# Gated-linear-attention phase: decay products moved from the Vector engine to GpSimd, TensorE pair loop reordered, and the output projection split so its non-GLA half runs early

A Trainium2 kernel in raw Bass, reviewed for correctness before it was run.

## The reference

~~~python
import jax, jax.numpy as jnp
from jax import lax
import numpy as np
D_MODEL = 1024
BATCH = 1
SEQ = 128
DEPTH = 2
DEC_BATCH = 1
DEC_SEQ = 128
PAST_LEN = 128
GRID_W = 64
GLA_HEADS = 4
GLA_DK = 64
GLA_DV = 128
GLA_KEY = GLA_HEADS * GLA_DK
GLA_VAL = GLA_HEADS * GLA_DV
GLA_GATE_RANK = 16
GLA_GATE_NORM = 16.0
GLA_CHUNK = 64
CONV_CH = 256
CONV_WIDTH = 31
NA_HEADS = 4
NA_HD = 64
NA_DIM = NA_HEADS * NA_HD
NA_WIN_ROWS = 8
NA_WIN_COLS = 16
NA_QBLOCK = 16
NA_KBLOCK = NA_QBLOCK + NA_WIN_COLS
MIX_WIDTH = GLA_VAL + CONV_CH + NA_DIM
IN_SPLITS = (GLA_KEY, GLA_KEY, GLA_VAL, GLA_VAL, 2 * GLA_GATE_RANK, 2 * CONV_CH, NA_DIM, NA_DIM, NA_DIM)
IN_WIDTH = 2 * GLA_KEY + 2 * GLA_VAL + 2 * GLA_GATE_RANK + 2 * CONV_CH + 3 * NA_DIM
N_EXPERTS = 64
TOP_K = 8
N_GROUPS = 8
TOPK_GROUPS = 4
EXPERT_DIM = 256
SHARED_DIM = 256
ROUTED_SCALE = 2.5
MOE_BLOCK = 128
EPS = 1e-6
kernel_name = 'hybrid_gla_conv_natten_moe_diffusion_step'
def rms_norm(x, g):
    xf = x.astype(jnp.float32)
    y = xf * lax.rsqrt(jnp.mean(xf * xf, axis=-1, keepdims=True) + EPS)
    return (y * g.astype(jnp.float32)).astype(x.dtype)
def layer_norm(x, g, b):
    xf = x.astype(jnp.float32)
    xc = xf - jnp.mean(xf, axis=-1, keepdims=True)
    y = xc * lax.rsqrt(jnp.mean(xc * xc, axis=-1, keepdims=True) + EPS)
    return (y * g.astype(jnp.float32) + b.astype(jnp.float32)).astype(x.dtype)
def to_heads(t, n_heads):
    b, n, w = t.shape
    return t.reshape(b, n, n_heads, w // n_heads).transpose(0, 2, 1, 3)
def from_heads(t):
    b, h, n, d = t.shape
    return t.transpose(0, 2, 1, 3).reshape(b, n, h * d)
def ada_mod(cvec, w_ada, b_ada):
    m = jax.nn.silu(cvec) @ w_ada + b_ada
    return jnp.split(m[..., None, :], 6, axis=-1)
def gla_chunked(q, k, v, log_a, s0):
    b, h, n, dk = q.shape
    dv = v.shape[-1]
    nc = n // GLA_CHUNK
    q = q.reshape(b, h, nc, GLA_CHUNK, dk)
    k = k.reshape(b, h, nc, GLA_CHUNK, dk)
    v = v.reshape(b, h, nc, GLA_CHUNK, dv)
    bc = jnp.cumsum(log_a.reshape(b, h, nc, GLA_CHUNK, dk), axis=3)
    causal = np.tril(np.ones((GLA_CHUNK, GLA_CHUNK), dtype=bool))[:, :, None]
    diff = bc[:, :, :, :, None, :] - bc[:, :, :, None, :, :]
    decay = jnp.exp(jnp.where(causal, diff, -jnp.inf))
    attn = jnp.sum(q[:, :, :, :, None, :] * k[:, :, :, None, :, :] * decay, axis=-1)
    o_intra = jnp.einsum('bhnij,bhnjv->bhniv', attn, v)
    b_last = bc[:, :, :, -1:, :]
    u = jnp.einsum('bhncd,bhncv->bhndv', k * jnp.exp(b_last - bc), v)
    g = jnp.exp(b_last[:, :, :, 0, :])
    def step(s, inp):
        g_n, u_n = inp
        return g_n[..., None] * s + u_n, s
    s_fin, s_prev = lax.scan(step, s0, (jnp.moveaxis(g, 2, 0), jnp.moveaxis(u, 2, 0)))
    s_prev = jnp.moveaxis(s_prev, 0, 2)
    o_inter = jnp.einsum('bhncd,bhndv->bhncv', q * jnp.exp(bc), s_prev)
    return (o_intra + o_inter).reshape(b, h, n, dv), s_fin
def gla_mixer(gq, gk, gv, gg, glr, w_gk, b_gk, out_norm, s0):
    f32 = jnp.float32
    b, n, _ = gq.shape
    q = to_heads(gq, GLA_HEADS).astype(f32) * GLA_DK ** -0.5
    k = to_heads(gk, GLA_HEADS).astype(f32)
    v = to_heads(gv, GLA_HEADS).astype(f32)
    lr = glr.reshape(b, n, 2, GLA_GATE_RANK).astype(f32)
    z = jnp.einsum('bnsr,srk->bnsk', lr, w_gk.astype(f32)) + b_gk.astype(f32)
    log_a = jax.nn.log_sigmoid(z) / GLA_GATE_NORM
    la_f = to_heads(log_a[:, :, 0], GLA_HEADS)
    la_b = to_heads(log_a[:, :, 1], GLA_HEADS)
    s0 = s0.astype(f32)
    o_f, s_f = gla_chunked(q, k, v, la_f, s0[:, 0])
    flip = lambda t: jnp.flip(t, axis=2)
    o_b, s_b = gla_chunked(flip(q), flip(k), flip(v), flip(la_b), s0[:, 1])
    o = rms_norm(o_f + flip(o_b), out_norm)
    out = from_heads(o) * jax.nn.silu(gg.astype(f32))
    return out.astype(gq.dtype), jnp.stack([s_f, s_b], axis=1).astype(gq.dtype)
def conv_module(a, dw_w, dw_b, ln_g, ln_b, w_pw):
    h = a[..., :CONV_CH] * jax.nn.sigmoid(a[..., CONV_CH:])
    pad = CONV_WIDTH // 2
    h = lax.conv_general_dilated(h, dw_w[:, None, :], window_strides=(1,), padding=[(pad, pad)],
                                 dimension_numbers=('NWC', 'WIO', 'NWC'), feature_group_count=CONV_CH) + dw_b
    h = jax.nn.silu(layer_norm(h, ln_g, ln_b))
    return h @ w_pw
def attend_dense(q, k, v):
    s = jnp.einsum('bhnd,bhld->bhnl', q, k).astype(jnp.float32) * NA_HD ** -0.5
    p = jax.nn.softmax(s, axis=-1).astype(v.dtype)
    return jnp.einsum('bhnl,bhld->bhnd', p, v)
def neighborhood_attention(q, k, v, k_ctx, v_ctx, rpb):
    b, nh, n, d = q.shape
    rows = n // GRID_W
    kr = min(NA_WIN_ROWS, rows)
    nb = GRID_W // NA_QBLOCK
    kw = kr * NA_KBLOCK
    r = np.arange(rows)
    key_rows = np.clip(r - kr // 2, 0, rows - kr)[:, None] + np.arange(kr)[None, :]
    blk = np.arange(nb)
    key_cols = np.clip(blk * NA_QBLOCK - NA_WIN_COLS // 2, 0, GRID_W - NA_KBLOCK)[:, None] + np.arange(NA_KBLOCK)[None, :]
    kidx = (key_rows[:, None, :, None] * GRID_W + key_cols[None, :, None, :]).reshape(rows, nb, kw)
    kg = k[:, :, kidx]
    vg = v[:, :, kidx]
    q_cols = blk[:, None] * NA_QBLOCK + np.arange(NA_QBLOCK)[None, :]
    win_start = np.clip(q_cols - NA_WIN_COLS // 2, 0, GRID_W - NA_WIN_COLS)
    kc = key_cols[:, None, :]
    in_win = (kc >= win_start[:, :, None]) & (kc < win_start[:, :, None] + NA_WIN_COLS)
    mask = np.broadcast_to(in_win[:, :, None, :], (nb, NA_QBLOCK, kr, NA_KBLOCK)).reshape(nb, NA_QBLOCK, kw)
    row_off = key_rows - r[:, None] + NA_WIN_ROWS - 1
    col_off = np.clip(kc - q_cols[:, :, None] + NA_WIN_COLS - 1, 0, 2 * NA_WIN_COLS - 2)
    bias = rpb[:, row_off[:, :, None, None, None], col_off[None, None, :, :, :]]
    bias = bias.transpose(0, 1, 3, 4, 2, 5).reshape(nh, rows, nb, NA_QBLOCK, kw).astype(jnp.float32)
    scale = NA_HD ** -0.5
    qb = q.reshape(b, nh, rows, nb, NA_QBLOCK, d)
    s_loc = jnp.einsum('bhrnqd,bhrnkd->bhrnqk', qb, kg).astype(jnp.float32) * scale + bias[None]
    s_loc = jnp.where(mask, s_loc, -jnp.inf)
    s_ctx = jnp.einsum('bhrnqd,bhld->bhrnql', qb, k_ctx).astype(jnp.float32) * scale
    p = jax.nn.softmax(jnp.concatenate([s_loc, s_ctx], axis=-1), axis=-1).astype(v.dtype)
    o = (jnp.einsum('bhrnqk,bhrnkd->bhrnqd', p[..., :kw], vg)
         + jnp.einsum('bhrnql,bhld->bhrnqd', p[..., kw:], v_ctx))
    return o.reshape(b, nh, n, d)
def moe(h, router_w, router_bias, w_gate, w_up, w_down, sh_gate, sh_up, sh_down):
    b, n, d = h.shape
    per_group = N_EXPERTS // N_GROUPS
    def block(t):
        scores = jax.nn.sigmoid((t @ router_w).astype(jnp.float32))
        biased = scores + router_bias.astype(jnp.float32)
        grp_score = jnp.sum(lax.top_k(biased.reshape(-1, N_GROUPS, per_group), 2)[0], axis=-1)
        top_grp = lax.top_k(grp_score, TOPK_GROUPS)[1]
        grp_keep = jnp.sum(jax.nn.one_hot(top_grp, N_GROUPS, dtype=jnp.float32), axis=1) > 0
        masked = jnp.where(jnp.repeat(grp_keep, per_group, axis=-1), biased, -jnp.inf)
        top_e = lax.top_k(masked, TOP_K)[1]
        sel = jnp.take_along_axis(scores, top_e, axis=-1)
        wts = sel / jnp.sum(sel, axis=-1, keepdims=True) * ROUTED_SCALE
        gate = jnp.einsum('tk,tke->te', wts, jax.nn.one_hot(top_e, N_EXPERTS, dtype=jnp.float32)).astype(t.dtype)
        act = jax.nn.silu(jnp.einsum('td,edf->tef', t, w_gate)) * jnp.einsum('td,edf->tef', t, w_up)
        routed = jnp.einsum('tef,efd->td', act * gate[:, :, None], w_down)
        shared = (jax.nn.silu(t @ sh_gate) * (t @ sh_up)) @ sh_down
        return routed + shared
    y = lax.map(block, h.reshape(-1, MOE_BLOCK, d))
    return y.reshape(b, n, d)
def trunk_layer(x, cvec, lw, gla_s0, k_ctx, v_ctx):
    sh1, sc1, g1, sh2, sc2, g2 = ada_mod(cvec, lw['w_ada'], lw['b_ada'])
    h = rms_norm(x, lw['norm_mix']) * (1 + sc1) + sh1
    split_points = [int(s) for s in np.cumsum(IN_SPLITS)[:-1]]
    gq, gk, gv, gg, glr, conv_in, nq, nk, nv = jnp.split(h @ lw['w_in'], split_points, axis=-1)
    gla_o, gla_state = gla_mixer(gq, gk, gv, gg, glr, lw['gla_w_gate'], lw['gla_b_gate'], lw['gla_out_norm'], gla_s0)
    conv_o = conv_module(conv_in, lw['conv_dw'], lw['conv_dw_b'], lw['conv_ln_g'], lw['conv_ln_b'], lw['conv_pw'])
    q = rms_norm(to_heads(nq, NA_HEADS), lw['na_q_norm'])
    k = rms_norm(to_heads(nk, NA_HEADS), lw['na_k_norm'])
    v = to_heads(nv, NA_HEADS)
    if k_ctx is None:
        na = attend_dense(q, k, v)
    else:
        na = neighborhood_attention(q, k, v, k_ctx, v_ctx, lw['na_rpb'])
    mix = jnp.concatenate([gla_o, conv_o, from_heads(na)], axis=-1) @ lw['w_out']
    x = x + g1 * mix
    h = rms_norm(x, lw['norm_ffn']) * (1 + sc2) + sh2
    x = x + g2 * moe(h, lw['router_w'], lw['router_bias'], lw['exp_w_gate'], lw['exp_w_up'], lw['exp_w_down'],
                     lw['sh_w_gate'], lw['sh_w_up'], lw['sh_w_down'])
    return x, gla_state, k, v
def setup_inputs(seed: int = 0) -> dict:
    key = jax.random.key(seed)
    keys = iter(jax.random.split(key, 40))
    def rnd(shape, scale):
        return jax.random.normal(next(keys), shape, jnp.float32) * scale
    L = DEPTH
    return {
        'x_prompt': rnd((BATCH, SEQ, D_MODEL), 1.0),
        'x_sample': rnd((DEC_BATCH, DEC_SEQ, D_MODEL), 1.0),
        'state_gla': rnd((DEC_BATCH, DEPTH, 2, GLA_HEADS, GLA_DK, GLA_DV), 0.3),
        'cache_na_k': rnd((DEC_BATCH, DEPTH, NA_HEADS, PAST_LEN, NA_HD), 1.0),
        'cache_na_v': rnd((DEC_BATCH, DEPTH, NA_HEADS, PAST_LEN, NA_HD), 1.0),
        'c': rnd((DEC_BATCH, D_MODEL), 1.0),
        'c_ctx': rnd((D_MODEL,), 1.0),
        'w_ada': rnd((L, D_MODEL, 6 * D_MODEL), 0.5 * D_MODEL ** -0.5),
        'b_ada': rnd((L, 6 * D_MODEL), 0.01),
        'norm_mix': 1.0 + rnd((L, D_MODEL), 0.01),
        'norm_ffn': 1.0 + rnd((L, D_MODEL), 0.01),
        'w_in': rnd((L, D_MODEL, IN_WIDTH), D_MODEL ** -0.5),
        'gla_w_gate': rnd((L, 2, GLA_GATE_RANK, GLA_KEY), GLA_GATE_RANK ** -0.5),
        'gla_b_gate': rnd((L, 2, GLA_KEY), 0.1),
        'gla_out_norm': 1.0 + rnd((L, GLA_DV), 0.01),
        'conv_dw': rnd((L, CONV_WIDTH, CONV_CH), CONV_WIDTH ** -0.5),
        'conv_dw_b': rnd((L, CONV_CH), 0.01),
        'conv_ln_g': 1.0 + rnd((L, CONV_CH), 0.01),
        'conv_ln_b': rnd((L, CONV_CH), 0.01),
        'conv_pw': rnd((L, CONV_CH, CONV_CH), CONV_CH ** -0.5),
        'na_q_norm': 1.0 + rnd((L, NA_HD), 0.01),
        'na_k_norm': 1.0 + rnd((L, NA_HD), 0.01),
        'na_rpb': rnd((L, NA_HEADS, 2 * NA_WIN_ROWS - 1, 2 * NA_WIN_COLS - 1), 0.1),
        'w_out': rnd((L, MIX_WIDTH, D_MODEL), MIX_WIDTH ** -0.5),
        'router_w': rnd((L, D_MODEL, N_EXPERTS), D_MODEL ** -0.5),
        'router_bias': rnd((L, N_EXPERTS), 0.01),
        'exp_w_gate': rnd((L, N_EXPERTS, D_MODEL, EXPERT_DIM), D_MODEL ** -0.5),
        'exp_w_up': rnd((L, N_EXPERTS, D_MODEL, EXPERT_DIM), D_MODEL ** -0.5),
        'exp_w_down': rnd((L, N_EXPERTS, EXPERT_DIM, D_MODEL), EXPERT_DIM ** -0.5),
        'sh_w_gate': rnd((L, D_MODEL, SHARED_DIM), D_MODEL ** -0.5),
        'sh_w_up': rnd((L, D_MODEL, SHARED_DIM), D_MODEL ** -0.5),
        'sh_w_down': rnd((L, SHARED_DIM, D_MODEL), SHARED_DIM ** -0.5),
    }
def reference(x_prompt, x_sample, state_gla, cache_na_k, cache_na_v, c, c_ctx, w_ada, b_ada, norm_mix, norm_ffn,
              w_in, gla_w_gate, gla_b_gate, gla_out_norm, conv_dw, conv_dw_b, conv_ln_g, conv_ln_b, conv_pw,
              na_q_norm, na_k_norm, na_rpb, w_out, router_w, router_bias, exp_w_gate, exp_w_up, exp_w_down,
              sh_w_gate, sh_w_up, sh_w_down):
    y_prompt = x_prompt
    y_sample = x_sample
    gla_states, ctx_keys, ctx_vals = [], [], []
    zero_state = jnp.zeros((x_prompt.shape[0], 2, GLA_HEADS, GLA_DK, GLA_DV), x_prompt.dtype)
    for l in range(DEPTH):
        lw = dict(w_ada=w_ada[l], b_ada=b_ada[l], norm_mix=norm_mix[l], norm_ffn=norm_ffn[l], w_in=w_in[l],
                  gla_w_gate=gla_w_gate[l], gla_b_gate=gla_b_gate[l], gla_out_norm=gla_out_norm[l],
                  conv_dw=conv_dw[l], conv_dw_b=conv_dw_b[l], conv_ln_g=conv_ln_g[l], conv_ln_b=conv_ln_b[l],
                  conv_pw=conv_pw[l], na_q_norm=na_q_norm[l], na_k_norm=na_k_norm[l], na_rpb=na_rpb[l],
                  w_out=w_out[l], router_w=router_w[l], router_bias=router_bias[l], exp_w_gate=exp_w_gate[l],
                  exp_w_up=exp_w_up[l], exp_w_down=exp_w_down[l], sh_w_gate=sh_w_gate[l], sh_w_up=sh_w_up[l],
                  sh_w_down=sh_w_down[l])
        y_prompt, s_l, k_l, v_l = trunk_layer(y_prompt, c_ctx, lw, zero_state, None, None)
        gla_states.append(s_l)
        ctx_keys.append(k_l)
        ctx_vals.append(v_l)
        y_sample, _, _, _ = trunk_layer(y_sample, c, lw, state_gla[:, l], cache_na_k[:, l], cache_na_v[:, l])
    new_state_gla = jnp.stack(gla_states, axis=1)
    new_cache_na_k = jnp.stack(ctx_keys, axis=1)
    new_cache_na_v = jnp.stack(ctx_vals, axis=1)
    return (y_prompt, y_sample, new_state_gla, new_cache_na_k, new_cache_na_v)
_drawn_inputs = setup_inputs
def setup_inputs(seed=0):
    import zlib
    import numpy as np
    out = dict(_drawn_inputs(seed))
    spreads = {}
    factors = {'state_gla': 16.096,
     'norm_mix': 2.793,
     'gla_out_norm': 17.209,
     'conv_dw_b': 8.201,
     'conv_ln_g': 76.699,
     'conv_ln_b': 87.179,
     'na_q_norm': 8.0,
     'na_k_norm': 21.453,
     'na_rpb': 37.144,
     'cache_na_k': 8.0,
     'cache_na_v': 8.0,
     'norm_ffn': 5.349}
    for name, (base, spread) in spreads.items():
        noise = np.random.default_rng([zlib.crc32(name.encode()), seed]).standard_normal(out[name].shape)
        drawn = base * np.exp(spread * noise) if base else spread * noise
        out[name] = __import__('jax').numpy.asarray(drawn.astype(out[name].dtype))
    for name, factor in factors.items():
        out[name] = (out[name] * factor).astype(out[name].dtype)
    return out
~~~

## The kernel before

This version passed the check below.

Parts that the change does not touch are left out, as marked.

~~~python
import concourse.bass as bass
from concourse import mybir
F32 = mybir.dt.float32
BF16 = mybir.dt.bfloat16
ALU = mybir.AluOpType
ACT = mybir.ActivationFunctionType
AX = mybir.AxisListType
P = 128
D = 1024
KT = D // P
DEPTH = 2
STREAMS = 2
HEADS = 4
DK = 64
DV = 128
PAIRS = HEADS // 2
RANK = 16
CONV_CH = 256
TAPS = 31
HALO = TAPS // 2
GRID_W = 64
WIN_ROWS = 8
WIN_COLS = 16
RPB_COLS = 2 * WIN_COLS - 1
RPB_HEAD = (2 * WIN_ROWS - 1) * RPB_COLS
IN_WIDTH = 2848
EXPERTS = 64
GROUPS = 8
PER_GROUP = EXPERTS // GROUPS
TOP_K = 8
TOP_GROUPS = 4
FF = 256
ROUTED_SCALE = 2.5
EPS = 1e-6
LEVELS = 7
NEVER = -1e30
SLOTS = 4
SLOT = 3 * KT * FF
ADA_CHUNKS = 12
ADA_FIRST = 4
IN_CHUNKS = [(1536, 544), (0, 512), (512, 512), (2080, 768), (1024, 512)]
OUT_CHUNKS = 2
PRE_SLOTS = 3
C_ADA = len(IN_CHUNKS)
C_OUT = C_ADA + ADA_CHUNKS
C_SH = C_OUT + OUT_CHUNKS
PRE = C_SH + 1
ADA_LATER = ADA_CHUNKS - ADA_FIRST
ADA_EARLY = 5
ADA_GLA = 9
UNITS_IN = [(0, 0, 2 * RANK, True, None)] + [(0, 2 * RANK + P * j, P, True, None) for j in range(4)]
# ... lines 52 to 55 left out
LAST_UNIT = [max(u for u, unit in enumerate(UNITS_IN) if unit[0] == c) for c in range(len(IN_CHUNKS))]
PROJ_BANKS = (2, 3, 6, 7)
STORES = 4
CAP = (96, 32)
FIRST = (0, CAP[0])
TILES = ((0, 64, 0), (64, 32, 0), (96, 32, 1))
SKEW = CAP[0] // CAP[1]
PASSES = STREAMS * P // CAP[1]
EPAIRS = EXPERTS // 2
TURN = SLOTS // 2
R_DW, R_DWB, R_LNG, R_LNB, R_ON, R_QN, R_KN, R_END = 0, 31, 32, 33, 34, 35, 36, 37
SIGNALS = """x_loaded c_loaded const_set const_step c_sig c_step first_in0 first_in1
# ... lines 68 to 86 left out
def build(nc, A):
    def sb(name, shape, dt=F32):
        return nc.alloc_sbuf_tensor(name, shape, dt)
    s = {name: nc.alloc_semaphore(name) for name in SIGNALS}
# ... lines 91 to 160 left out
    E = h[:, :, :].rearrange("p s (l n) -> p s l n", n=P)
    X = hT[:, :, :].rearrange("p k n -> p (k n)").rearrange("p (b l n) -> p b l n", b=2, n=P)
# ... lines 163 to 177 left out
    G = [tmf[:, 128 * b:128 * (b + 1)].bitcast(BF16).rearrange("p (s n) -> p s n", s=STREAMS)
         for b in range(3)]
    S = [tmf[:, 384 + 256 * b:384 + 256 * (b + 1)].rearrange("p (s n) -> p s n", s=STREAMS)
# ... lines 181 to 201 left out
    ps = nc.alloc_psum_tensor("ps", [P, 8, 512], F32)
    def bank(b, lo=0, hi=512):
        return ps[:, b, lo:hi]
    def ada_product(w, out):
# ... lines 206 to 209 left out
        return last
    def ada_weights(slot):
        return ring[:, slot, 0:KT * 512].rearrange("p (k n) -> p k n", k=KT)
    def ada_columns(which, n):
# ... lines 214 to 219 left out
    CONSTANTS = ((cs, 0.0), (ident, 0.0), (flip, 0.0), (pick, 0.0), (mf, 1.0), (mb, 1.0), (suf, 1.0), (maskf, 1.0),
# ... lines 221 to 223 left out
    with nc.Block() as block:
        @block.gpsimd
        def _(pool):
            count = [0]
            def step(ins):
                count[0] += 1
                ins.then_inc(s["const_step"], 1)
            def steps_done():
                pool.wait_ge(s["const_step"], count[0])
            def keep(view, cond, fill, base, pattern, mult):
                step(nc.gpsimd.affine_select(out=view, in_=view, compare_op=cond, fill=fill, base=base,
# ... lines 235 to 242 left out
            number(expert_no[:], [[0, EXPERTS]], mult=1)
            def halves(lv):
                w = P >> (lv + 1)
                return ([t[:, lv, :].rearrange("p (b a r) -> p b a r", a=2, r=w)[:, :, a, :]
                         for t in (mf, mb, maskf, maskb)] for a in range(2))
            pool.wait_ge(s["const_set"], len(CONSTANTS))
            keep(ident[:], ALU.not_equal, 1.0, 0, [[-1, P]], 1)
            keep(flip[:], ALU.not_equal, 1.0, -(P - 1), [[1, P]], 1)
# ... lines 251 to 299 left out
        def _(sp):
            sp.dma_start(craw[:, 0, 0, :], A["c_ctx"].rearrange("(p k) -> p k", k=KT)).then_inc(s["c_loaded"], 16)
            sp.dma_start(craw[:, 0, 1, :], A["c"][0].rearrange("(p k) -> p k", k=KT)).then_inc(s["c_loaded"], 16)
            for n in range(ADA_FIRST):
                sp.dma_start(ada_weights(n), ada_columns(0, n)).then_inc(first_in[n], 16)
            for st, name in ((0, "x_prompt"), (1, "x_sample")):
                sp.dma_start(x[:, st, :], A[name][0]).then_inc(s["x_loaded"], 16)
            sp.wait_ge(s["x_loaded"], 32)
        @block.tensor
        def _(pe):
            pe.wait_ge(s["c_step"], 1)
            for n in range(ADA_FIRST):
                pe.wait_ge(first_in[n], 16)
                ada_product(ada_weights(n), ps[:, n, 0:P]).then_inc(s["first_done"], 1)
        @block.scalar
        def _(act):
# ... lines 316 to 331 left out
    def dma_in(eng, out, in_, sem):
        eng.dma_start(out, in_).then_inc(sem, 16)
    def pre_slot(n):
        return n % PRE_SLOTS
    def pre_loaded(eng, n):
        eng.wait_ge(chunk_in[pre_slot(n)], 16 * (n // PRE_SLOTS + 1))
    def load_gate_up(eng, slot, weights, sem):
        for j, w in enumerate(weights):
# ... lines 340 to 348 left out
    def chunk_used(eng, n):
# ... lines 350 to 353 left out
        elif n < C_SH:
            eng.wait_ge(s["mix_shown"], 2 * (n - C_OUT + 1))
        else:
            eng.wait_ge(s["sh_done"], STREAMS)
    chunk_in = [s["chunk_in0"], s["chunk_in1"], s["chunk_in2"]]
    expert_in = [s["expert_in0"], s["expert_in1"], s["expert_in2"], s["expert_in3"]]
    N_SMALL, N_VEC, N_ATTN = 18, 8, 2 * HEADS + 2
# ... lines 361 to 363 left out
    with nc.Block() as block:
        @block.sync
        def _(sp):
# ... lines 367 to 422 left out
            for k in range(SLOTS):
# ... lines 424 to 427 left out
                else:
                    sp.wait_ge(s["st_kept"], 1)
                    sp.wait_ge(s["go_ready"], STREAMS)
                    sp.wait_ge(s["stored"], 16 * STORES * (layer + 1))
# ... lines 432 to 456 left out
        def rsqrt_act(act, link, k, v, r0):
            act.wait_ge(s["var_ready"], k + 1)
            link(nc.scalar.activation(r0, v, ACT.Ln))
            nc.scalar.activation(r0, r0, ACT.Exp, scale=-0.5).then_inc(s["root_ready"], 1)
        def numbers(k, part):
            at, n = ((0, 2), (10, 2), (20, 16), (100, 4), (120, 4), (140, 2))[k]
            return sm[:, at + n * part:at + n * (part + 1)]
        N_IN, N_CONV, N_QK, N_GLA, N_FFN = 0, 1, 2, 3, 5
        conv_mean = sm[:, 150:152]
# ... lines 466 to 468 left out
        def ada_bank(m):
            return bank(m % 2 if m < ADA_EARLY else 4 + m % 2 if m < ADA_GLA else 5, 0, P)
        @block.tensor
        def _(pe):
            mm = nc.tensor.matmul
            def show(n, st, b):
                for c in range(4):
                    last = mm(bank(b, P * c, P * (c + 1)), pick[:, c, st, :], ada[:, n, :], start=True, stop=True)
                return last
            def modulation(k):
                for st in range(STREAMS):
# ... lines 480 to 484 left out
            def turn_h(k):
                for st in range(STREAMS):
                    pe.wait_ge(s["h_ready"], STREAMS * k + st + 1)
                    ht = h[:, st, :].rearrange("t (p k) -> t k p", k=KT)
                    for kt in range(KT):
                        last = nc.tensor.transpose(bank(4 * st + kt // 4, P * (kt % 4), P * (kt % 4 + 1)),
                                                   ht[:, kt, :], ident[:])
                    last.then_inc(s["hT_shown"], 1)
            def ada_step(m):
                pre_loaded(pe, C_ADA + m)
                if m == 0:
                    pe.wait_ge(s["la_ready"], STREAMS)
                elif m == ADA_EARLY + 1:
                    pe.wait_ge(s["cat_conv"], 1)
                elif m > ADA_GLA:
                    pe.wait_ge(s["ada_kept"], m)
                elif m != ADA_EARLY and m > 1:
                    pe.wait_ge(s["ada_kept"], m - 1)
                ada_product(ada_weights(pre_slot(C_ADA + m)), ada_bank(m)).then_inc(s["ada_done"], 1)
            modulation(0)
            turn_h(0)
# ... lines 506 to 512 left out
            for u, (c, c0, w, by_channel, st) in enumerate(UNITS_IN):
                if u == 0 or UNITS_IN[u - 1][0] != c:
                    pre_loaded(pe, c)
                if u >= len(PROJ_BANKS):
                    pe.wait_ge(s["proj_kept"], u - len(PROJ_BANKS) + 1)
                cw = IN_CHUNKS[c][1]
                wt = ring[:, pre_slot(c), 0:KT * cw].rearrange("p (k n) -> p k n", k=KT)[:, :, c0:c0 + w]
                b = PROJ_BANKS[u % len(PROJ_BANKS)]
                for kt in range(KT):
                    if by_channel:
                        last = mm(ps[0:w, b, 0:STREAMS * P], wt[:, kt, :], hT[:, kt, :],
                                  start=(kt == 0), stop=(kt == KT - 1))
                    else:
                        last = mm(bank(b, 0, w), hT[:, kt, P * st:P * (st + 1)], wt[:, kt, :],
                                  start=(kt == 0), stop=(kt == KT - 1))
                last.then_inc(s["proj_done"], 1)
                if u == 4:
# ... lines 530 to 588 left out
            pe.wait_ge(s["ada_kept"], ADA_EARLY)
            blocks = [(p0[:, i, :]) for i in range(HEADS)]
            blocks += [p1[:, i, P * j:P * (j + 1)] for i in range(HEADS) for j in range(2)]
            for i, block_in in enumerate(blocks):
                last = nc.tensor.transpose(bank(i // 4, P * (i % 4), P * (i % 4 + 1)), block_in, ident[:])
# ... lines 594 to 596 left out
            for e in range(2):
                for a in range(PAIRS):
                    hh, i = 2 * a + e, 2 * e + a
                    c0 = 2 * HEADS * DK + DK * hh
                    out = ps[DK * e:DK * (e + 1), 3, :]
                    mm(out[:, 256 * a:256 * a + P], nax[:, 0, c0:c0 + DK], pT[:, i, :], start=True, stop=True)
                    out1 = out[:, 256 * a + P:256 * (a + 1)]
                    mm(out1, nax[:, 1, c0:c0 + DK], pT[:, HEADS + 2 * i, :], start=True, stop=False)
                    last = mm(out1, kvc[:, 1, DK * hh:DK * (hh + 1)], pT[:, HEADS + 2 * i + 1, :],
                              start=False, stop=True)
            last.then_inc(s["pv_shown"], 1)
            def decays(g):
                st, a, dr = g // 4, g // 2 % 2, g % 2
                if g:
                    pe.wait_ge(s["E_ready"], g)
                m = (mf, mb)[dr]
                for b in range(2):
                    last = mm(bank(b), la[:, st, dr, P * a:P * (a + 1)],
                              m[:, 4 * b:4 * (b + 1), :].rearrange("p l n -> p (l n)"), start=True, stop=True)
                last.then_inc(s["decay_shown"], 1)
            def pairs(g):
                st, a, dr = g // 4, g // 2 % 2, g % 2
                pe.wait_ge(s["X_ready"], g + 1)
                for e in range(2):
                    if g:
                        pe.wait_ge(s["masked"], 2 * (g - 1) + e + 1)
                    r = slice(DK * e, DK * (e + 1))
                    for lv in range(LEVELS + (dr == 0)):
                        out = bank((2, 6)[e] + lv // 4, P * (lv % 4), P * (lv % 4 + 1))
                        if lv < LEVELS:
                            last = mm(out, X[r, dr, lv, :], X[r, dr, lv, :], start=True, stop=True)
                        else:
                            last = mm(out, kT[r, a, P * st:P * (st + 1)], qT[r, a, P * st:P * (st + 1)],
                                      start=True, stop=True)
                    last.then_inc(s["pair_shown"], 1)
            def outputs(g):
                st, a = g // 4, g // 2 % 2
                if a == 0:
                    pe.wait_ge(s["ada_kept"], (ADA_GLA, ADA_CHUNKS)[st])
                for e in range(2):
                    pe.wait_ge(s["att_ready"], 2 * (g // 2) + e + 1)
                    hh = 2 * a + e
                    out = bank(4 + st, DV * hh, DV * (hh + 1))
                    last = mm(out, att[:, a, e, :], v[:, st, DV * hh:DV * (hh + 1)], start=True, stop=(st == 0))
                    if st == 1:
                        for dr in range(2):
                            last = mm(out, qd[:, a, dr, :], s0[:, dr, hh, :], start=False, stop=(dr == 1))
                    last.then_inc(s["o_shown"], 1)
            pe.wait_ge(s["cat_na"], 1)
            pe.wait_ge(s["cat_conv"], 1)
            decays(0)
            for g in range(8):
                if g + 1 < 8:
                    decays(g + 1)
                if ADA_GLA + g < ADA_CHUNKS:
                    ada_step(ADA_GLA + g)
                pairs(g)
                if g % 2:
                    outputs(g)
            pe.wait_ge(s["masked"], 16)
            for a in range(PAIRS):
                nc.tensor.transpose(bank(2, P * a, P * (a + 1)), kT[:, a, 0:P], ident[:])
            for dr in range(2):
                last = mm(bank(3, 256 * dr, 256 * (dr + 1)), suf[:, dr, :], la[:, 0, dr, :], start=True, stop=True)
            last.then_inc(s["st_pre"], 1)
            pe.wait_ge(s["kd_ready"], 1)
            for dr in range(2):
                for hh in range(HEADS):
                    last = mm(ps[0:DK, 6 + dr, DV * hh:DV * (hh + 1)], kd[:, dr, DK * hh:DK * (hh + 1)],
                              v[:, 0, DV * hh:DV * (hh + 1)], start=True, stop=True)
            last.then_inc(s["st_shown"], 1)
            for st in range(STREAMS):
                pe.wait_ge(s["go_ready"], st + 1)
                for hh in range(HEADS):
                    last = nc.tensor.transpose(bank(st, P * hh, P * (hh + 1)), gg[:, st, P * hh:P * (hh + 1)], ident[:])
                last.then_inc(s["goT_shown"], 1)
            pe.wait_ge(s["bias_in"], 64)
            pe.wait_ge(s["cat_gla"], STREAMS)
            pe.wait_ge(s["st_kept"], 1)
            for half in range(2):
                pre_loaded(pe, C_OUT + half)
                w = ring[:, pre_slot(C_OUT + half), 0:KT * 512].rearrange("p (k n) -> p k n", k=KT)
                for st in range(STREAMS):
                    show(4 + half, st, (4, 5, 0, 1)[2 * half + st])
                    for kt in range(KT):
                        last = mm(bank(PROJ_BANKS[2 * half + st]), cat[:, kt, P * st:P * (st + 1)], w[:, kt, :],
                                  start=(kt == 0), stop=(kt == KT - 1))
                    last.then_inc(s["mix_shown"], 1)
            pe.wait_ge(s["x_mid"], 4)
            modulation(1)
            turn_h(1)
            pe.wait_ge(s["hT_ready"], 2 * STREAMS)
            for st in range(STREAMS):
                for kt in range(KT):
                    last = mm(bank(2 + 4 * st, 0, EXPERTS), hT[:, kt, P * st:P * (st + 1)], wr[:, kt, :],
                              start=(kt == 0), stop=(kt == KT - 1))
                last.then_inc(s["logits_shown"], 1)
            for st in range(STREAMS):
                for half in range(2):
                    last = show(10 + half, st, 4 * st + half)
            last.then_inc(s["g2_shown"], 1)
            pe.wait_ge(s["chosen_ready"], 1)
            pe.wait_ge(s["scored"], STREAMS)
            mm(bank(2, 0, EXPERTS), suf[:, 1, :], sel[:, 0, :], start=True, stop=True)
            mm(bank(2, 64, 64 + EXPERTS), suf[:, 1, :], sel[:, 1, :], start=True, stop=False)
            mm(bank(2, 64, 64 + EXPERTS), ones[:], sel[:, 0, :], start=False, stop=True)
            mm(bank(2, 128, 128 + EXPERTS), ones[:], sel[:, 0, :], start=True, stop=False)
            mm(bank(2, 128, 128 + EXPERTS), ones[:], sel[:, 1, :], start=False, stop=True)
            for st in range(STREAMS):
                last = mm(ps[0:EXPERTS, 2, 192:192 + EXPERTS], sel[:, st, :], ones[:, 0:EXPERTS], start=(st == 0),
                          stop=(st == STREAMS - 1))
            last.then_inc(s["counted"], 1)
            shared = ring[:, pre_slot(C_SH), :]
            pe.wait_ge(s["shared_in"], 48)
            pe.wait_ge(s["g2_kept"], 1)
            for st in range(STREAMS):
                for kt in range(KT):
                    last = mm(bank(4 + st), hT[:, kt, P * st:P * (st + 1)], gate_up(shared, kt),
                              start=(kt == 0), stop=(kt == KT - 1))
                last.then_inc(s["sh_gu"], 1)
                if st == 0:
# ... lines 718 to 733 left out
            def gather(X_bank, onehot, half):
                for k in range(KT // 2):
                    for st in range(STREAMS):
                        for part in range(3):
                            last = mm(bank(X_bank, P * k, P * (k + 1)), hs[:, part, st, KT // 2 * half + k, :],
                                      onehot[:, st],
                                      start=(st == 0 and part == 0), stop=(st == STREAMS - 1 and part == 2))
                return last
            def gate_up_pair(b, slots):
                for kt in range(KT):
                    for first, n, c in TILES:
                        last = mm(ps[first:first + n, 4, :], X_e[:, b, kt, first:first + n],
                                  gate_up(ring[:, slots[c], :], kt), start=(kt == 0), stop=(kt == KT - 1))
                return last
            def turn_pair(weights):
                for st in range(STREAMS):
                    nc.tensor.transpose(bank(5, FF + P * st, FF + P * (st + 1)),
                                        weights[:, st], ident[:])
            def turn_acts(b):
                a_in = acts[:, b, :].rearrange("t (p j) -> t j p", j=2)
                for j in range(2):
                    last = nc.tensor.transpose(bank(5, P * j, P * (j + 1)), a_in[:, j, :], ident[:])
                return last
            def down_pair(turned, slots, half):
                for j in range(2):
                    for first, n, c in TILES:
                        last = mm(ps[first:first + n, 7, :], turned[:, P * j + first:P * j + first + n],
                                  down(ring[:, slots[c], :], j, half), start=(j == 0), stop=(j == 1))
                return last
            def scatter(turned, y):
                for st in range(STREAMS):
                    for half in range(2):
                        last = mm(bank(2 * st + half), turned[:, FF + P * st:FF + P * (st + 1)],
                                  y[:, 512 * half:512 * (half + 1)], start=False, stop=False, skip_group_check=True)
                return last
            pe.wait_ge(s["G_ready"], 1)
            pe.wait_ge(s["hs3"], STREAMS)
# ... lines 771 to 847 left out
        def _(act):
# ... lines 849 to 853 left out
            def two(b):
                return ps[:, b:b + 2, :].rearrange("p b n -> p (b n)")
            def squares(k):
                for st in range(STREAMS):
# ... lines 858 to 874 left out
            for u, (c, c0, w, by_channel, st) in enumerate(UNITS_IN):
                act.wait_ge(s["proj_done"], u + 1)
                b = PROJ_BANKS[u % len(PROJ_BANKS)]
                wide = bank(b, 0, STREAMS * P)
                if u == 0:
                    last = nc.scalar.copy(lrT[0:2 * RANK, :], ps[0:2 * RANK, b, 0:STREAMS * P])
                elif c == 0:
                    last = nc.scalar.copy(ci[:, u - 1, :], wide)
                elif c == 1 and u < 7:
                    last = nc.scalar.mul(qT[:, u - 5, :], wide, float(DK) ** -0.5)
                elif c == 1:
# ... lines 886 to 913 left out
            act.wait_ge(s["pw_shown"], 1)
            nc.scalar.copy(cat[:, 4:6, :], bank(4).rearrange("p (o n) -> p o n", o=2)).then_inc(s["cat_conv"], 1)
            rsqrt_act(act, link, N_QK, numbers(N_QK, 1), numbers(N_QK, 2))
            act.wait_ge(s["nT_shown"], 1)
# ... lines 918 to 938 left out
            load_bias(act, layer, ADA_FIRST, ADA_CHUNKS, s["bias_in"])
            act.wait_ge(s["pv_shown"], 1)
            nc.scalar.copy(cat[:, 6:8, :], bank(3).rearrange("p (a n) -> p a n", a=2)).then_inc(s["cat_na"], 1)
            nc.scalar.activation(tm[:].rearrange("p l n -> p (l n)"), gg[:].rearrange("p s n -> p (s n)"),
                                 ACT.Sigmoid).then_inc(s["gg_sig"], 1)
            for g in range(8):
# ... lines 945 to 947 left out
                if g >= 2:
                    act.wait_ge(s["X_ready"], g - 1)
                nc.scalar.activation(E[:, g % 2, :, :], two(0).rearrange("p (l n) -> p l n", n=P), ACT.Exp)\
                  .then_inc(s["E_ready"], 1)
                if 1 <= g <= ADA_CHUNKS - ADA_GLA:
                    keep_ada(ADA_GLA - 1 + g)
# ... lines 954 to 957 left out
            act.wait_ge(s["st_shown"], 1)
            act.wait_ge(s["X_ready"], 8)
            nc.scalar.copy(hflat[0:DK, 0:1024], ps[0:DK, 6:8, :].rearrange("p b n -> p (b n)")).then_inc(s["st_kept"], 1)
            for st in range(STREAMS):
                rsqrt_act(act, link, N_GLA + st, numbers(N_GLA + st, 1), numbers(N_GLA + st, 2))
            for st in range(STREAMS):
                act.wait_ge(s["goT_shown"], st + 1)
                nc.scalar.mul(cat[:, 0:4, P * st:P * (st + 1)], bank(st).rearrange("p (k n) -> p k n", n=P),
                              vecT[:, 0, R_ON:R_ON + 1]).then_inc(s["cat_gla"], 1)
            act.wait_ge(s["bias_next"], 64)
# ... lines 968 to 982 left out
            last.then_inc(s["g2_kept"], 1)
            for part, left, done in ((1, "rest1", "hs2"), (2, "rest2", "hs3")):
                for st in range(STREAMS):
                    act.wait_ge(s[left], st + 1)
                    nc.scalar.copy(hs[:, part, st], h[:, st, :].rearrange("t (n k) -> t k n", k=KT))\
                      .then_inc(s[done], 1)
            for st in range(STREAMS):
# ... lines 990 to 995 left out
            def keep_X(b, half):
                return nc.scalar.copy(X_e[:, b, KT // 2 * half:KT // 2 * (half + 1), :],
                                      bank(6).rearrange("p (k n) -> p k n", n=P))
            act.wait_ge(s["X_shown"], 1)
# ... lines 1000 to 1038 left out
        def _(dve):
# ... lines 1040 to 1045 left out
            def two(b):
                return ps[:, b:b + 2, :].rearrange("p b n -> p (b n)")
            tmflat = tm[:].rearrange("p l n -> p (l n)")
            def modulate(k, norm):
# ... lines 1050 to 1100 left out
            link(tt(sq, nax[:, :, 0:512], nax[:, :, 0:512], ALU.mult))
            link(nc.vector.tensor_reduce(numbers(N_QK, 0), sq.rearrange("p s (g d) -> p (s g) d", d=DK), AX.X, ALU.add))
            rsqrt_dve(dve, link, N_QK, *[numbers(N_QK, j) for j in range(5)], 1.0 / DK)
            r = numbers(N_QK, 4)
            link(ts(r.rearrange("p (s g) -> p s g", s=2)[:, :, 0:HEADS], r.rearrange("p (s g) -> p s g", s=2)[:, :, 0:HEADS],
                    float(DK) ** -0.5, None, ALU.mult))
            for st in range(STREAMS):
                last = tt(nq[:, st, :].rearrange("p (g d) -> p g d", d=DK),
                          nax[:, st, 0:512].rearrange("p (g d) -> p g d", d=DK),
                          r[:, 8 * st:8 * (st + 1)].unsqueeze(2).broadcast_to([P, 8, DK]), ALU.mult)
            last.then_inc(s["nq_ready"], 1)
            for st in range(STREAMS):
                dve.wait_ge(s["scores_shown"], st + 1)
                sc = ps[:, 2:4, 0:256] if st == 0 else ps[:, 6:8, :]
                link(nc.vector.tensor_reduce(mx[:, 4 * st:4 * st + 4].rearrange("p (e a) -> p e a", e=2),
                                             sc.rearrange("p e (a k) -> p e a k", a=2), AX.X, ALU.max))
                ts(mx[:, 4 * st:4 * st + 4], mx[:, 4 * st:4 * st + 4], -1.0, None, ALU.mult).then_inc(s["max_ready"], 1)
            dve.wait_ge(s["p_exp"], STREAMS)
            link(nc.vector.reciprocal(p_inv, p_sum))
            tt(p0, p0, p_inv[:, 0:4].unsqueeze(2).broadcast_to([P, 4, P]), ALU.mult)
            tt(p1, p1, p_inv[:, 4:8].unsqueeze(2).broadcast_to([P, 4, 2 * P]), ALU.mult).then_inc(s["p_ready"], 1)
            dve.wait_ge(s["gg_sig"], 1)
            ggf = gg[:].rearrange("p s n -> p (s n)")
            link(tt(ggf, ggf, tmflat, ALU.mult))
            def decayed(g):
                st, a, dr = g // 4, g // 2 % 2, g % 2
                dve.wait_ge(s["E_ready"], g + 1)
                if g >= 2:
                    dve.wait_ge(s["pair_shown"], 2 * (g - 1))
                q_, k_ = (t[:, a, P * st:P * (st + 1)] for t in (qT, kT))
                for lv in range(LEVELS):
                    w = P >> (lv + 1)
                    for part, src in ((0, (k_, q_)[dr]), (1, (q_, k_)[dr])):
                        views = [t.rearrange("p (b a r) -> p b a r", a=2, r=w)[:, :, part, :]
                                 for t in (X[:, dr, lv, :], E[:, dr, lv, :], src)]
                        last = tt(*views, ALU.mult)
                if st == 1:
                    last = tt(qd[:, a, dr, :], E[:, dr, LEVELS, :], q_, ALU.mult)
                last.then_inc(s["X_ready"], 1)
            def combine(g):
                st, a, dr = g // 4, g // 2 % 2, g % 2
                n = LEVELS + (dr == 0)
                for e in range(2):
                    dve.wait_ge(s["pair_shown"], 2 * g + e + 1)
                    if st == 1 and dr == 0:
                        dve.wait_ge(s["o_shown"], 2 * a + e + 1)
                    b = (2, 6)[e]
                    tt(tm[:, 0:n, :], two(b).rearrange("p (l n) -> p l n", n=P)[:, 0:n, :],
                       (maskf, maskb)[dr][:, 0:n, :], ALU.mult).then_inc(s["masked"], 1)
                    dve.wait_ge(s["masked"], 2 * g + e + 1)
                    levels = tm[:, 0:n, :].rearrange("p l n -> p n l")
                    if dr == 0:
                        link(nc.vector.tensor_reduce(att[:, a, e, :], levels, AX.X, ALU.add))
                    else:
                        link(nc.vector.tensor_reduce(att2[:, 0:P], levels, AX.X, ALU.add))
                        tt(att[:, a, e, :], att[:, a, e, :], att2[:, 0:P], ALU.add).then_inc(s["att_ready"], 1)
                        dve.wait_ge(s["att_ready"], 2 * (g // 2) + e + 1)
            dve.wait_ge(s["pv_shown"], 1)
            decayed(0)
            for g in range(8):
                if g + 1 < 8:
                    decayed(g + 1)
                combine(g)
            dve.wait_ge(s["st_exp"], 1)
            for dr in range(2):
                last = tt(kd[:, dr, :], kd[:, dr, :], bank(2, 0, 256), ALU.mult)
            last.then_inc(s["kd_ready"], 1)
            for st in range(STREAMS):
                dve.wait_ge(s["o_shown"], 4 * (st + 1))
                o = bank(4 + st).rearrange("p (h n) -> p h n", n=DV)
                t4 = tm[:, 4 * st:4 * (st + 1), :]
                o_copy = hflat[:, 1024 + 512 * st:1536 + 512 * st].rearrange("p (h n) -> p h n", n=DV)
                link(nc.vector.tensor_copy(o_copy, o))
                link(tt(t4, o_copy, o_copy, ALU.mult))
                link(nc.vector.tensor_reduce(numbers(N_GLA + st, 0), t4, AX.X, ALU.add))
                rsqrt_dve(dve, link, N_GLA + st, *[numbers(N_GLA + st, j) for j in range(5)], 1.0 / DV)
                link(tt(t4, o_copy, numbers(N_GLA + st, 4).unsqueeze(2).broadcast_to([P, HEADS, DV]), ALU.mult))
                g4 = gg[:, st, :].rearrange("p (h n) -> p h n", n=DV)
                tt(g4, g4, t4, ALU.mult).then_inc(s["go_ready"], 1)
            dve.wait_ge(s["go_ready"], STREAMS)
            for half in range(2):
                for st in range(STREAMS):
                    u = 2 * half + st
                    dve.wait_ge(s["mix_shown"], u + 1)
                    t = tmflat[:, 512 * (u % 2):512 * (u % 2 + 1)]
                    nc.vector.tensor_copy(t, bank((4, 5, 0, 1)[u])).then_inc(s["dve_step"], 1)
                    count[0] += 1
                    dve.wait_ge(s["dve_step"], count[0])
                    link(tt(t, t, bank(PROJ_BANKS[u]), ALU.mult))
                    xs = x[:, st, 512 * half:512 * (half + 1)]
                    tt(xs, xs, t, ALU.add).then_inc(s["x_mid"], 1)
# ... lines 1192 to 1243 left out
            def onehot(out, pair, places):
                for c, (first, cap) in enumerate(zip(FIRST, CAP)):
                    last = tt(out[:, :, first:first + cap],
                              places[:, first:first + cap].unsqueeze(1).broadcast_to([P, STREAMS, cap]),
                              place[:, :, bass.ds(pair * 2 + c, 1)].broadcast_to([P, STREAMS, cap]), ALU.is_equal)
                return last
            def weigh(out, places, pair):
                for c, (first, cap) in enumerate(zip(FIRST, CAP)):
                    last = tt(out[:, :, first:first + cap], places[:, :, first:first + cap],
                              gate[:, :, bass.ds(pair * 2 + c, 1)].broadcast_to([P, STREAMS, cap]), ALU.mult)
                return last
            dve.wait_ge(s["places"], 1)
            onehot(G[0], 0, wanted[:, 0, :]).then_inc(s["G_ready"], 1)
# ... lines 1257 to 1307 left out
                                    dve.sem_inc(s[name], k)
                    with dve.Else():
                        dve.sem_inc(s["over_want"], PASSES)
                        for name, k in (("over_G", 1), ("over_GS", 1), ("over_act", 1), ("over_Yk", 2)):
                            dve.sem_inc(s[name], k * (PASSES - 1))
            dve.wait_ge(s["scattered"], EPAIRS + 1)
            for st in range(STREAMS):
                link(tt(tmflat, two(2 * st), g2[:, st, :], ALU.mult))
                link(tt(x[:, st, :], x[:, st, :], tmflat, ALU.add))
        @block.gpsimd
        def _(pool):
            pool.wait_ge(s["attn_in"], 16 * N_ATTN)
            nc.gpsimd.tensor_tensor(biasr, biasr, maskr[:].unsqueeze(1).broadcast_to([P, HEADS, P]), ALU.add)\
              .then_inc(s["bias_ready"], 1)
            pool.wait_ge(s["small_in"], 16 * N_SMALL)
            pool.wait_ge(s["nq_ready"], 1)
            nc.gpsimd.tensor_tensor(kco.rearrange("p (h d) -> p h d", h=HEADS),
                                    nq[:, 0, 256:512].rearrange("p (h d) -> p h d", h=HEADS),
                                    gk[:].unsqueeze(1).broadcast_to([P, HEADS, DK]), ALU.mult).then_inc(s["kco_ready"], 1)
            pool.wait_ge(s["kco_ready"], 1)
            dma_in(pool, A["new_cache_na_k"][0, layer].rearrange("h t d -> t h d"),
                   kco.rearrange("p (h d) -> p h d", h=HEADS), s["stored"])
            dma_in(pool, A["new_cache_na_v"][0, layer].rearrange("h t d -> t h d"),
                   nax[:, 0, 512:768].rearrange("p (h d) -> p h d", h=HEADS), s["stored"])
            pool.wait_ge(s["st_kept"], 1)
            for dr in range(2):
                dma_in(pool, A["new_state_gla"][0, layer, dr].rearrange("h d v -> d h v"),
                       hflat[0:DK, 512 * dr:512 * (dr + 1)].rearrange("p (h v) -> p h v", h=HEADS), s["stored"])
            pool.wait_ge(s["stored"], layer * (16 * STORES) + 16 * STORES)
            pool.wait_ge(s["hT_shown"], 2 * STREAMS)
            for part, kept, left in ((0, "hs1", "rest1"), (1, "hs2", "rest2")):
                for st in range(STREAMS):
                    pool.wait_ge(s[kept], st + 1)
                    nc.gpsimd.tensor_tensor(h[:, st, :].rearrange("t (n k) -> t k n", k=KT),
                                            h[:, st, :].rearrange("t (n k) -> t k n", k=KT), hs[:, part, st],
                                            ALU.subtract).then_inc(s[left], 1)
    with nc.Block() as block:
        @block.gpsimd
        def _(pool):
            for name in SIGNALS:
                if name not in ("stored", "const_step", "x_loaded", "c_sig", "c_step", "y_out", "c_loaded", "const_set",
                                "first_in0", "first_in1", "first_in2", "first_in3", "first_done", "first_kept",
                                "first_bias"):
                    pool.sem_clear(s[name])
    layers.__exit__(None, None, None)
    with nc.Block() as block:
        @block.sync
        def _(sp):
            sp.dma_start(A["y_prompt"][0], x[:, 0, :]).then_inc(s["y_out"], 16)
            sp.dma_start(A["y_sample"][0], x[:, 1, :]).then_inc(s["y_out"], 16)
            sp.wait_ge(s["y_out"], 32)
_INS = ["x_prompt", "x_sample", "state_gla", "cache_na_k", "cache_na_v", "c", "c_ctx", "w_ada", "b_ada", "norm_mix",
# ... lines 1360 to 1362 left out
_OUTS = [("y_prompt", (1, 128, 1024)), ("y_sample", (1, 128, 1024)), ("new_state_gla", (1, 2, 2, 4, 64, 128)),
         ("new_cache_na_k", (1, 2, 4, 128, 64)), ("new_cache_na_v", (1, 2, 4, 128, 64))]
def kernel(**inputs):
# ... lines 1366 to 1370 left out
    for name in _INS:
        a = _np.ascontiguousarray(inputs[name])
        arrays[f"in_{name}"] = a
        tensors[name] = nc.dram_tensor(f"in_{name}", a.shape, F32, kind="ExternalInput").ap()
    for name, shape in _OUTS:
        tensors[name] = nc.dram_tensor(f"out_{name}", shape, F32, kind="ExternalOutput").ap()
    build(nc, tensors)
    r = _run(nc, [arrays], core_ids=[0])
    return tuple(r.results[0][f"out_{name}"] for name, _ in _OUTS)
~~~

## The change

The change shortens the serial chain of the GLA phase. The products that build `X` and `qd` from `E`, `qT` and `kT` leave the busy Vector queue for GpSimd, so they can run beside `combine`. TensorE now issues `pairs(g)` first, computes decays two steps ahead, and delays `outputs` until after the next group's pairs. The output projection is split: the conv and attention tiles of `cat` are multiplied while the GLA normalisation is still running, and the four GLA tiles are added into the same banks afterwards.

~~~diff
--- before.py
+++ after.py
@@ -644,16 +644,18 @@
                     last.then_inc(s["o_shown"], 1)
             pe.wait_ge(s["cat_na"], 1)
             pe.wait_ge(s["cat_conv"], 1)
             decays(0)
+            decays(1)
             for g in range(8):
-                if g + 1 < 8:
-                    decays(g + 1)
+                pairs(g)
                 if ADA_GLA + g < ADA_CHUNKS:
                     ada_step(ADA_GLA + g)
-                pairs(g)
-                if g % 2:
-                    outputs(g)
+                if g + 2 < 8:
+                    decays(g + 2)
+                if g % 2 == 0 and g:
+                    outputs(g - 1)
+            outputs(7)
             pe.wait_ge(s["masked"], 16)
             for a in range(PAIRS):
                 nc.tensor.transpose(bank(2, P * a, P * (a + 1)), kT[:, a, 0:P], ident[:])
             for dr in range(2):
@@ -664,25 +666,31 @@
                 for hh in range(HEADS):
                     last = mm(ps[0:DK, 6 + dr, DV * hh:DV * (hh + 1)], kd[:, dr, DK * hh:DK * (hh + 1)],
                               v[:, 0, DV * hh:DV * (hh + 1)], start=True, stop=True)
             last.then_inc(s["st_shown"], 1)
+            def mix(half, st, tiles):
+                w = ada_weights(pre_slot(C_OUT + half))
+                for kt in tiles:
+                    last = mm(bank(PROJ_BANKS[2 * half + st]), cat[:, kt, P * st:P * (st + 1)], w[:, kt, :],
+                              start=(kt == HEADS), stop=(kt == HEADS - 1))
+                return last
+            for half in range(2):
+                pre_loaded(pe, C_OUT + half)
+                if half == 1:
+                    pe.wait_ge(s["st_kept"], 1)
+                for st in range(STREAMS):
+                    mix(half, st, range(HEADS, KT))
             for st in range(STREAMS):
                 pe.wait_ge(s["go_ready"], st + 1)
                 for hh in range(HEADS):
                     last = nc.tensor.transpose(bank(st, P * hh, P * (hh + 1)), gg[:, st, P * hh:P * (hh + 1)], ident[:])
                 last.then_inc(s["goT_shown"], 1)
             pe.wait_ge(s["bias_in"], 64)
             pe.wait_ge(s["cat_gla"], STREAMS)
-            pe.wait_ge(s["st_kept"], 1)
             for half in range(2):
-                pre_loaded(pe, C_OUT + half)
-                w = ring[:, pre_slot(C_OUT + half), 0:KT * 512].rearrange("p (k n) -> p k n", k=KT)
                 for st in range(STREAMS):
                     show(4 + half, st, (4, 5, 0, 1)[2 * half + st])
-                    for kt in range(KT):
-                        last = mm(bank(PROJ_BANKS[2 * half + st]), cat[:, kt, P * st:P * (st + 1)], w[:, kt, :],
-                                  start=(kt == 0), stop=(kt == KT - 1))
-                    last.then_inc(s["mix_shown"], 1)
+                    mix(half, st, range(HEADS)).then_inc(s["mix_shown"], 1)
             pe.wait_ge(s["x_mid"], 4)
             modulation(1)
             turn_h(1)
             pe.wait_ge(s["hT_ready"], 2 * STREAMS)
@@ -1121,23 +1129,8 @@
             tt(p1, p1, p_inv[:, 4:8].unsqueeze(2).broadcast_to([P, 4, 2 * P]), ALU.mult).then_inc(s["p_ready"], 1)
             dve.wait_ge(s["gg_sig"], 1)
             ggf = gg[:].rearrange("p s n -> p (s n)")
             link(tt(ggf, ggf, tmflat, ALU.mult))
-            def decayed(g):
-                st, a, dr = g // 4, g // 2 % 2, g % 2
-                dve.wait_ge(s["E_ready"], g + 1)
-                if g >= 2:
-                    dve.wait_ge(s["pair_shown"], 2 * (g - 1))
-                q_, k_ = (t[:, a, P * st:P * (st + 1)] for t in (qT, kT))
-                for lv in range(LEVELS):
-                    w = P >> (lv + 1)
-                    for part, src in ((0, (k_, q_)[dr]), (1, (q_, k_)[dr])):
-                        views = [t.rearrange("p (b a r) -> p b a r", a=2, r=w)[:, :, part, :]
-                                 for t in (X[:, dr, lv, :], E[:, dr, lv, :], src)]
-                        last = tt(*views, ALU.mult)
-                if st == 1:
-                    last = tt(qd[:, a, dr, :], E[:, dr, LEVELS, :], q_, ALU.mult)
-                last.then_inc(s["X_ready"], 1)
             def combine(g):
                 st, a, dr = g // 4, g // 2 % 2, g % 2
                 n = LEVELS + (dr == 0)
                 for e in range(2):
@@ -1154,13 +1147,9 @@
                     else:
                         link(nc.vector.tensor_reduce(att2[:, 0:P], levels, AX.X, ALU.add))
                         tt(att[:, a, e, :], att[:, a, e, :], att2[:, 0:P], ALU.add).then_inc(s["att_ready"], 1)
                         dve.wait_ge(s["att_ready"], 2 * (g // 2) + e + 1)
-            dve.wait_ge(s["pv_shown"], 1)
-            decayed(0)
             for g in range(8):
-                if g + 1 < 8:
-                    decayed(g + 1)
                 combine(g)
             dve.wait_ge(s["st_exp"], 1)
             for dr in range(2):
                 last = tt(kd[:, dr, :], kd[:, dr, :], bank(2, 0, 256), ALU.mult)
@@ -1328,8 +1317,26 @@
             dma_in(pool, A["new_cache_na_k"][0, layer].rearrange("h t d -> t h d"),
                    kco.rearrange("p (h d) -> p h d", h=HEADS), s["stored"])
             dma_in(pool, A["new_cache_na_v"][0, layer].rearrange("h t d -> t h d"),
                    nax[:, 0, 512:768].rearrange("p (h d) -> p h d", h=HEADS), s["stored"])
+            def decayed(g):
+                st, a, dr = g // 4, g // 2 % 2, g % 2
+                pool.wait_ge(s["E_ready"], g + 1)
+                if g >= 2:
+                    pool.wait_ge(s["pair_shown"], 2 * (g - 1))
+                q_, k_ = (t[:, a, P * st:P * (st + 1)] for t in (qT, kT))
+                for lv in range(LEVELS):
+                    w = P >> (lv + 1)
+                    for part, src in ((0, (k_, q_)[dr]), (1, (q_, k_)[dr])):
+                        views = [t.rearrange("p (b a r) -> p b a r", a=2, r=w)[:, :, part, :]
+                                 for t in (X[:, dr, lv, :], E[:, dr, lv, :], src)]
+                        last = nc.gpsimd.tensor_tensor(*views, ALU.mult)
+                if st == 1:
+                    last = nc.gpsimd.tensor_tensor(qd[:, a, dr, :], E[:, dr, LEVELS, :], q_, ALU.mult)
+                last.then_inc(s["X_ready"], 1)
+            pool.wait_ge(s["pv_shown"], 1)
+            for g in range(8):
+                decayed(g)
             pool.wait_ge(s["st_kept"], 1)
             for dr in range(2):
                 dma_in(pool, A["new_state_gla"][0, layer, dr].rearrange("h d v -> d h v"),
                        hflat[0:DK, 512 * dr:512 * (dr + 1)].rearrange("p (h v) -> p h v", h=HEADS), s["stored"])
~~~

## The check

The check is the build for the chip, then a run in the instruction-level simulator with its race detector on. The run must end, and the outputs must be finite and agree with the reference within bounds. The ways it can end:

A. it passes
B. a data race: two accesses to the same memory (SBUF, PSUM or DRAM) that nothing orders, a PSUM bank conflict among them
C. a semaphore race: a wait that different increments can meet, or an increment or clear that is not ordered with a wait and can change what the wait sees
D. deadlock or hang: instructions wait on each other for ever, whether the build finds the cycle, the simulator stops, or the run times out
E. NaN or inf turns up in an output or on the way
F. wrong values: finite, but they differ from the reference by more than the check allows
G. a read of memory that was never written or still holds another tile's data, or an access out of bounds
H. the build refuses the kernel: no space, an operand or instruction that the hardware rules do not allow, or a check of the builder such as low-precision accumulation
I. the chip stops the program with an error

## The review, before the run

**`E` (aliases `h`), now ACT to Pool.** Pool waits `E_ready, g + 1` before reading `E[:, dr]`. ACT overwrites that buffer at g+2 only after `X_ready` reaches g+1 (`act.wait_ge(s["X_ready"], g - 1)`). Later overwrites are also covered. ACT's `hflat[0:DK, 0:1024]` waits `X_ready, 8`. DVE's `o_copy` follows `combine(7)`, whose `pair_shown` 16 comes from `pairs(7)`, which waited `X_ready` 8. Safe.

**`X` (aliases `hT`), now Pool to PE.** `pairs(g)` waits `X_ready, g + 1`. Pool reuses half `dr` after `pair_shown, 2 * (g - 1)`, which is both heads of `pairs(g-2)`. Projection reads of `hT` precede `pv_shown`, which Pool waits for. The next `hT` write follows `hT_shown`, which PE gives after the last pairs. The two `part` views tile each level, so no element is left unwritten; level 7 of `X` is never read.

**`qd`.** It is written once per (a, dr) for g≥4, as the instruction that increments `X_ready`. PE has passed `X_ready` 8 before `outputs(7)` and 6 before `outputs(5)`.

**One increment per 14 or 15 Pool instructions.** The Trainium skill's GPSIMD Engine Reference says program order is no barrier between cores. It also says an instruction completes only when all eight cores are done, and each core works in order. The last instruction's increment therefore covers the earlier ones. No instruction in one call of `decayed` reads or overwrites what another in that call wrote, and a later call rewrites a half of `X` only after its `pair_shown` wait, so no Pool-internal wait is missing.

**Waits that DVE lost (`pv_shown`, `E_ready`).** Its next writes, `tm` and `att`, follow `pair_shown`, which PE gives after PV. The earlier `ggf` product on `tm` is linked on the same queue.

**PE loop, checked for cycles.**
- `pairs(0)` needs `X_ready` 1, from `decays(0)`, already issued.
- `pairs(1)` needs `X_ready` 2, from `decays(1)`, and `masked` 1 and 2.
- `ada_step(10)` needs `ada_kept` 10. ACT gives it after exp(1), using `ada_done` 10 from g=0.
- `ada_step(11)` needs `ada_kept` 11. ACT gives it after exp(2), using `ada_done` 11 from g=1; exp(2) used `decays(2)`, also issued at g=0.
- `combine(4)` needs `o_shown` 1 and 2, from `outputs(1)` at g=2. `combine(6)` needs 3 and 4, from `outputs(3)` at g=4. Both precede the matching pairs, so nothing waits on its own future.
- `outputs` runs for 1, 3, 5, 7 once each. Bank 5 is still protected by `ada_kept` 12.

**PSUM for the early mix.** Banks 2 and 3: DVE reads bank 2 before `kd_ready`. The exponential that feeds `kd` from bank 3 precedes `st_exp`, hence also `kd_ready`, which PE has waited for. Banks 6 and 7 keep the `st_kept` wait before half 1. `combine`'s reads are closed by `masked` 16.

**Split accumulation.** Each bank gets `start` at kt=4 and `stop` at kt=3. Between the two parts PE writes only banks 0, 1, 4 and 5. By the skill's PSUM page a start clears bits only in its own bank, so the open groups in 2, 3, 6 and 7 survive. `gate_up_pair` already holds several groups open at once.

**Operands of the early mix.** `cat` tiles 4 to 7 are covered by `cat_conv` and `cat_na`; ACT's later write touches tiles 0 to 3. The weights are covered by `pre_loaded` on slots 2 and 0, at 96 and 112. `chunk_used` releases them on `mix_shown`, which still comes from the last use.

**Legality and numerics.** All Pool operands are in SBUF and use the call form already present for `biasr`. The products are unchanged. Only the order of eight partial sums changes, a rounding-level effect that could matter only at a near-tie in the router.

**Least trusted.** The handover of `X`/`hT` and `X_ready` to Pool, since some aliases are in unseen lines. Next is the unseen SP order before the `C_OUT` loads, which must not depend on `goT_shown` or `cat_gla`.

A 86%, B 5%, C 1%, D 3%, E 0.5%, F 2%, G 1%, H 1%, I 0.5%.

Forecast: A.

## The result

The version passed the check.

## Which parts matter

Each of these was run through the same check:

- the change without its part at lines 1332 to 1332 (from `pool.wait_ge(s["st_kept"], 1)`) of the kernel before: deadlocked ("DeadlockException: Deadlock detected! / simulate(): machine quiescent with 43 timeline(s) still parked — deadlock: /   core 0 I-1521: parked on DeviceAcquire { device: Engine { engine: PE, component: WAIT_STAGE }, role: OTHER, parts: DeviceParts { mask: 65535, mode: 0 } }")

## Why

**What the run with a part left out shows.** That part is the block inserted on the Pool queue before `pool.wait_ge(s["st_kept"], 1)`, namely `decayed` and its eight calls. Vector's copy of `decayed` is also gone, so in the printed code nothing increments `X_ready`.

On PE the order is `decays(0)`, `decays(1)`, then `pairs(0)`, whose first wait is `X_ready` 1. The holder is not later in some queue; it is missing. ACT gets no further than its wait at g=2 on `X_ready` 1, and may stop earlier in left-out lines, since `ada_step(9)` and `decays(2)` stand behind `pairs(0)` on PE. DVE stops in `combine(0)` on `pair_shown` 1. Pool stops on `st_kept`, which ACT signals only after `X_ready, 8`. The message names a PE wait stage and 43 parked timelines, which fits. It does not say which wait I-1521 is.

**Place in the Pool queue.** The calls precede Pool's `st_kept` wait. Placed after it, they would close a cycle: Pool would wait for `st_kept`, which ACT gives only after `X_ready` 8 from those same calls (not run).

**`E` and `X` under the new writer.** ACT refills `E[:, g % 2]` after `act.wait_ge(s["X_ready"], g - 1)`, so `decayed(g-2)` has finished. Pool refills `X[:, dr]` after `pool.wait_ge(s["pair_shown"], 2 * (g - 1))`, which means both heads of `pairs(g-2)`. In the new loop `decays(g)` also stands behind `pairs(g-2)` on PE, so Pool's `E_ready` wait may already imply this; the ACT wait that would link the two is in left-out lines.

**Banks 0 and 1, two steps ahead.** `decays(g + 2)` writes the banks that ACT's exponential reads. Inside `decays`, `pe.wait_ge(s["E_ready"], g)` makes step n wait for exponential n-1, so the look-ahead does not overwrite an unread result.

**Delayed `outputs`.** `combine(4)` waits `o_shown` 1 and 2, given by `outputs(1)` in trip g=2. `pairs(5)` waits `masked` 9, which `combine(4)` gives. If `outputs(1)` stood after `pairs(5)`, PE would wait on DVE and DVE on an instruction later in PE's queue (not run). The second pair of counts, 3 and 4, comes from `outputs(3)` in trip g=4, before `pairs(7)`.

**Early half of the projection.** Half 0 uses banks 2 and 3. PE has waited for `kd_ready`, which DVE gives after reading bank 2. The reader of bank 3 is in left-out lines. Half 1 uses banks 6 and 7, which ACT copies into `hflat`; `pe.wait_ge(s["st_kept"], 1)` now stands before that half. Leaving that wait in its old place, after the transposes, would let PE write banks that ACT might still be reading (not run).

**Accumulation across the gap.** The start is at `kt == HEADS` and the stop at `kt == HEADS - 1`, the first and last tiles in the new order. Between the halves PE writes only banks 0, 1, 4 and 5. On a chip, keeping `start=(kt == 0)` would have restarted each bank at the second half and dropped tiles 4 to 7 (not run).

**Not settled.** The PE reorder and the projection split were not run alone. The aliases of `kco`, `tm` and the small buffers lie partly in left-out lines; for those only the pass of the whole version speaks. No run shows a speed gain.

## On a chip

No chip run is shown, and a simulator pass with the race detector says nothing of speed there. The Trainium skill's SBUF page says a Vector instruction with two SBUF inputs and a GpSimd instruction that reads SBUF shut each other out, so the `att` and `att2` add in `combine` can block with Pool's products. That no Pool product reads another's output, so the unsynchronised cores are harmless here, rests on the code.

## The review in hindsight

The forecast was right. What decided it was counting each wait to its increment: `outputs(1)` at g=2 before `combine(4)`, `X_ready` against ACT's and PE's thresholds, and the `st_kept` wait kept before half 1.

There are three gaps. The review never says what guards banks 0 and 1 against `decays(g + 2)`; the line is `pe.wait_ge(s["E_ready"], g)`. It does not check where the calls stand on Pool relative to `pool.wait_ge(s["st_kept"], 1)`, although ACT's `st_kept` depends on `X_ready` 8. It also states as fact that the exponential reading bank 3 precedes `st_exp`, although those ACT lines are left out above. None of these changes the outcome.

## What to carry to other kernels

When work moves from one engine to another, find every increment it made and check that the new queue makes them. Here the version without the Pool part, and so with no printed source of `X_ready`, deadlocked. Then look at what the new queue waits for before and after the moved work. When an accumulation is split in time, check that start and stop sit on the first and last tiles issued and that no other start hits its bank and quadrants in between.
